# A transformer block with convolution, differential attention and product-key experts

A Trainium2 kernel in raw Bass, and a series of changes to it. Each change is traced through the code, then its result is given.

The kernel streams weight blocks through `raw`; the scalar engine casts each to `whi`, and GPSIMD or the vector engine forms the remainder `wlo`, so that the tensor engine can multiply in three passes. Blocks are counted by `raw_in`, `hi_done`, `lo_done` and `blk_done`, and results collect in `bank0` to `bank3` and the four-bank `quad`. For the last 160 tokens GPSIMD gathers expert rows into a ring of `RING` = 4 slots, and the vector engine's `dot` and `extra_dot` multiply them with the tokens, paced by `rows_in` and `rows_used`. For the earlier tokens the vector engine sums gates with `sum_gate`, and GPSIMD scatters them into a DRAM spill once `sum_ok` is high enough. Semaphores order the engines against each other, and `drain` orders dependent instructions on one engine.

## The inputs

The reference program's inputs, by name, type and shape:

~~~text
x: float32 [1, 512, 2048]
p: float32 [1, 1, 512, 256]
w_in: float32 [1, 2048, 9216]
b_gate: float32 [1, 4096]
conv_dw_w: float32 [1, 31, 1, 1024]
conv_dw_b: float32 [1, 1024]
conv_ln_g: float32 [1, 1024]
conv_ln_b: float32 [1, 1024]
conv_w_out: float32 [1, 1024, 2048]
attn_lambda_q1: float32 [1, 64]
attn_lambda_k1: float32 [1, 64]
attn_lambda_q2: float32 [1, 64]
attn_lambda_k2: float32 [1, 64]
attn_subln_g: float32 [1, 128]
attn_w_o: float32 [1, 1024, 2048]
w_out: float32 [1, 2048, 2048]
ln1_g: float32 [1, 2048]
ln1_b: float32 [1, 2048]
peer_w_q: float32 [1, 2048, 2048]
peer_sub_keys: float32 [1, 8, 2, 128, 128]
peer_u: float32 [1, 16384, 2048]
peer_v: float32 [1, 16384, 2048]
ln2_g: float32 [1, 2048]
ln2_b: float32 [1, 2048]
ple_w_proj: float32 [1, 256, 2048]
ple_w_gate: float32 [1, 2048, 2048]
ple_b_gate: float32 [1, 2048]
~~~

## The kernel

This version passes the check below. Parts that the changes do not touch are left out, as marked.

~~~python
from contextlib import ExitStack
import concourse.bass as bass
from concourse import mybir
P = 128
F32 = mybir.dt.float32
F32R = mybir.dt.float32r
U32 = mybir.dt.uint32
ALU = mybir.AluOpType
ACT = mybir.ActivationFunctionType
AX = mybir.AxisListType
D = 2048
T = 512
TT = T // P
KD = D // P
CH = 1024
NH = 8
W = 31
NK = 128
TOPK = 16
PH = 8
ALPHA = 2.0 ** 0.25
LAM0 = 0.2
EPS = 1e-5
# ... lines 24 to 41 left out
NB = B8 + 2 * U8
NU = NB // 2
AHEAD = 4
FIRST_GATE_TAIL = 3 * NH
TD = T - P
NX = 32
TU = TD - NX
NJ = P // NX
NP = PH * TOPK
NRT = 6
PRE = 8
SOFT = 3
POST = PRE + 8 * NRT
RING = 4
NXP = NP // NJ
NUP = NXP + NP
N_TOP, N_REST = 4, 4
NCAND = N_TOP * TOPK + (TOPK - N_TOP) * N_REST
V_ROWS = [(0, 0, 0, 1, 2, 2, 2, 2), (1, 1, 1, 2, 1, 2, 1, 2), (1, 2, 1, 2, 1, 2, 1, 2), (1, 2, 1, 2, 1, 2, 1, 2),
          (1, 1, 1, 2, 1, 1, 1, 2), (1, 2, 1, 2, 1, 2, 1, 2), (1, 1, 1, 1, 0, 0, 0, 0)]
V_EARLY, V_LOOPED, V_EVE, V_LAST = 4, 4, 5, 6
V_PER = sum(V_ROWS[V_LOOPED])
V_START = [sum(sum(r) for r in V_ROWS[:n]) for n in range(V_EARLY + 1)]
# ... lines 65 to 67 left out
assert V_START[V_LOOPED] % 4 == 0 and 2 * V_PER % 4 == 0 and V_START[V_EARLY - 1] >= NXP
NTG = 24
TILE_DOTS = [j % 4 != 3 for j in range(32)]
POST_DOTS = [j % 5 != 4 and j < 20 for j in range(4 * (64 - POST))]
assert sum(TILE_DOTS) == NTG and NTG * NRT + sum(POST_DOTS) == NUP and NTG % RING == 0
assert NTG < NXP <= 2 * NTG
PUTS = 3 * NP
PUT_ROW = [6 + 150 * j // PUTS for j in range(PUTS)]
SUM_BLOCKS = 200
PUT_HEADS = [(a, h) for h in range(7) for a in (0, 1)]
PUT_HEADS += [(2, 0), (0, 7), (2, 1), (1, 7)] + [(2, h) for h in range(2, 8)]
PUT_ORDER = [(a, h * TOPK + k) for a, h in PUT_HEADS for k in range(TOPK)]
assert sorted(PUT_ORDER) == [(a, n) for a in range(TD // P) for n in range(NP)]
LEAD = 2
DVE_LO = B5 + 4 * PRE
C_BIAS, C_LNG, C_LNB, C_SLOPE, NCPAR = W, W + 1, W + 2, W + 3, W + 5
V_LN1G, V_LN1B, V_LN2G, V_LN2B, V_PLEB, V_BG, V_SUB = 0, 16, 32, 48, 64, 80, 112
NPV = 113
def build(nc, ws, xT, pT, cpar, pvec, lamT, keysT, u_tab, v_tab, out):
    out2 = out.rearrange("b t d -> (b t) d")
    gate_sp = nc.dram_tensor("gate_spill", (2 * KD, P, T), F32).ap()
    eg_sp = nc.dram_tensor("expert_spill", (NK, P, 2, TU), F32).ap()
    eg_flat = eg_sp.rearrange("k p c (t o) -> (k p c t) o", o=1)
    with ExitStack() as ctx:
        def sem(name):
            return ctx.enter_context(nc.semaphore(name))
        KB = 1024
        base = 16512
        size = 212832 - 64
        ctx.enter_context(nc.sbuf_tensor("arena", [P, size // 4], F32))
        def at(name, offset, shape, dt=F32):
            n = 4
            for s in shape[1:]:
                n *= s
            assert offset + n <= size, (name, offset + n, size)
            return nc.alloc_sbuf_tensor_at(name, shape, dt, offset=base + offset)
# ... lines 104 to 127 left out
        def small(name, shape, dt=F32):
            n = 4
            for s in shape[1:]:
                n *= s
            t = at(name, c[0], shape, dt)
            c[0] += (n + 31) // 32 * 32
            return t
        ident = small("ident", [P, P])
        ones = small("ones", [P, P])
        iota = small("iota", [P, NK])
        par = small("par", [P, NH, NCPAR])
        pv = small("pv", [P, NPV])
        lamv = small("lamv", [64, 4])
        lamp = small("lamp", [64, 2])
        lame = small("lame", [P, 2])
        nlam = small("nlam", [P, 1])
        sub8 = small("sub8", [P, 1])
        eps = small("eps", [P, 1])
        gcol = small("gcol", [P, TD // P])
        sel = small("sel", [P, NX])
        o_phase = c[0]
        glu = small("glu", [P, W - 1 + T])
        sg = small("sg", [P, T])
        sc = small("sc", [P, 2, T])
        aN = small("aN", [P, T])
        cur = small("cur", [P, NCPAR])
        nmx = small("nmx", [P, 2])
# ... lines 155 to 213 left out
        pick = small("pick", [P, 2, TT, PH, TOPK])
        gn = small("gn", [P, TT, PH, TOPK])
        pab = small("pab", [P, 4, 2 * NP], U32)
        assert c[0] <= o_c
        c[0] = o_after_ln
        pabf = small("pabf", [P, 4, 2 * NP])
        pij = small("pij", [P, 2, 2 * NP])
        term = small("term", [P, 2, 2 * NP])
        assert c[0] <= o_after_ln + 8 * KB
        c[0] = o_phase
        gd = small("gd", [P, NP])
        idf = small("idf", [P, NP])
        idx = small("idx", [P, NP], U32)
        hd = small("hd", [P, NP])
        xg = small("xg", [P, 2, NXP])
        hx = small("hx", [P, NXP])
        goff = small("goff", [P, TD // P, NP], U32)
        gval = small("gval", [P, TD // P, NP])
        o_route = c[0]
        gflat = small("gflat", [P, TD // P, NP])
        gone = small("gone", [P, TD // P, NP])
        same = small("same", [P, 3, NP])
        xsrc = small("xsrc", [P, 2, NP])
        c[0] = o_route
        hg = small("hg", [P, 2, 2, 2, TU])
        wt = small("wt", [P, 2, TU])
        o_route_end = c[0]
        c[0] = max(c[0], o_after_ln + 8 * KB)
        hst = small("hst", [P, 2, TU])
# ... lines 243 to 257 left out
        ps = [ctx.enter_context(nc.psum_tensor(f"bank{i}", [P, T], F32)) for i in range(4)]
        quad = ctx.enter_context(nc.psum_tensor("quad", [P, D], F32))
# ... lines 260 to 302 left out
        zero_out = sem("zero_out")
        soft_in = sem("soft_in")
        soft_exp = sem("soft_exp")
        offs_ok = sem("offs_ok")
        sum_ok = sem("sum_ok")
        put = [sem(f"put{a}") for a in range(TD // P)]
        evac5 = sem("evac5")
        gelu_out = [sem("gelu_out0"), sem("gelu_out1")]
        hg_first = [sem(f"hg_first{i}") for i in range(2)]
        hg_in = [sem(f"hg_in{i}") for i in range(2)]
        x1t_full = sem("x1t_full")
        x1e_full = sem("x1e_full")
        x1e_ok = sem("x1e_ok")
# ... lines 316 to 345 left out
        def _(sp):
            def load_unit(u, s):
                nxt = sp.snap(u + 2)
                for half in range(2):
                    sp.wait_ge(lo_done, 2 * u + (half + 1))
                    sp.dma_start(raw[:, s, half], ws[nxt, :, half]).then_inc(raw_in[2 * s + half], 16)
# ... lines 352 to 361 left out
            with sp.Fori(0, NK // 4) as i:
# ... lines 363 to 365 left out
                sp.dma_start(eg_sp[bass.ds(k4, 4), :, 1].rearrange("k p t -> p k t"),
                             zero[:].unsqueeze(1).broadcast_to((P, 4, TU))).then_inc(zero_out, 16)
            with sp.Fori(NK // 4, (U1 + U1T) // 2) as i:
                for s in range(2):
                    load_unit(2 * i + s, s)
            def load_gates(j, s):
                j = sp.snap(j)
                sp.dma_start(gl[:, s, 0], gate_sp[j]).then_inc(gl_in[s], 16)
                sp.dma_start(gl[:, s, 1], gate_sp[j + KD]).then_inc(gl_in[s], 16)
# ... lines 375 to 387 left out
            def load_x(j, s):
                j = sp.snap(j)
                sp.dma_start(xr[:, s], xT[:, j]).then_inc(xr_in[s], 16)
# ... lines 391 to 402 left out
            def expert_loads(first, n):
                with sp.Fori(0, n) as i:
                    for s in range(2):
                        load_unit(2 * i + first + (B4 // 2 + s), s)
            def load_hg(k, s):
                k2 = sp.snap(k * 2)
                sp.dma_start(hg[:, s], eg_sp[bass.ds(k2, 2)].rearrange("k p c t -> p k c t")
                             ).then_inc(hg_in[s], 16)
# ... lines 411 to 436 left out
        def _(pool):
            nc.gpsimd.memset(ones[:], 1.0)
            nc.gpsimd.memset(eps[:], EPS)
            nc.gpsimd.memset(zero[:], 0.0)
            nc.gpsimd.iota(gcol[:], [[P, TD // P]], base=TU, channel_multiplier=1,
                           allow_small_or_imprecise_dtypes=True)
            nc.gpsimd.memset(ident[:], 0.0)
            nc.gpsimd.memset(glu[:, 0:W - 1], 0.0)
            nc.gpsimd.iota(iota[:], [[1, NK]], base=0, channel_multiplier=0,
                           allow_small_or_imprecise_dtypes=True)
            nc.gpsimd.iota(nd[:], [[1, T]], base=-(T - P), channel_multiplier=-1,
                           allow_small_or_imprecise_dtypes=True)
            pool.drain()
            nc.gpsimd.affine_select(out=ident[:], in_=ident[:], compare_op=ALU.not_equal, fill=1.0,
                                    base=0, pattern=[[-1, P]], channel_multiplier=1)
            nc.gpsimd.affine_select(out=nd[:], in_=nd[:], compare_op=ALU.is_ge, fill=-1e30,
                                    base=T - P, pattern=[[-1, T]], channel_multiplier=1)
            pool.drain().then_inc(const_ok, 1)
            def lo_part(b, s):
                pool.wait_ge(hi_done, b + 1)
                nc.gpsimd.tensor_tensor(wlo[:, s], raw[:, s // 2, s % 2], whi[:, s].bitcast(F32),
                                        ALU.subtract).then_inc(lo_done, 1)
            def lo_parts(first, n):
                with pool.Fori(0, n // 4) as i:
                    for s in range(4):
                        lo_part(4 * i + (first + s), s)
            def sum_squares(i, n):
                for k in range(1, n, 2):
                    pool.wait_ge(ln[i]["sqr"], k + 1)
                    this = sqo[i][:, k // 2 % 2]
                    if k == 1:
                        ad = nc.gpsimd.tensor_copy(sqsum[i][:], this)
                    else:
                        pool.drain()
                        ad = nc.gpsimd.tensor_tensor(sqsum[i][:], sqsum[i][:], this, ALU.add)
                    ad.then_inc(ln[i]["sqr_sum"], 1)
            def spread_picks():
                pool.wait_ge(xsrc_ok, 1)
                for j in range(NJ):
                    pool.dma_start(xg[j * NX:(j + 1) * NX], xsrc[P - NX:P, :, j * NXP:(j + 1) * NXP]
                                   ).then_inc(xg_in, 16)
            def put_gate(a, n):
                if n == 0:
                    pool.wait_ge(zero_out, 16 * NK // 4)
                if n % TOPK == 0 and n:
                    pool.wait_ge(put[a], 16 * n)
                here = slice(0, min(P, TU - a * P))
                nc.gpsimd.indirect_dma_start(
                    eg_flat, bass.IndirectOffsetOnAxis(ap=goff[here, a, n:n + 1], axis=0),
                    gval[here, a, n:n + 1], None).then_inc(put[a], 16)
            def put_gates(n):
                these = [j for j in range(PUTS) if PUT_ROW[j] == n]
                if these:
                    pool.wait_ge(sum_ok, these[-1] + 1)
                for j in these:
                    put_gate(*PUT_ORDER[j])
            def gather_u():
                for n in range(NUP):
                    if n >= RING:
                        pool.wait_ge(rows_used, n - RING + 1)
                    if n == RING // 2:
                        pool.wait_ge(offs_ok, 1)
                    at_col = xg[:, 0, n:n + 1].bitcast(U32) if n < NXP else idx[:, n - NXP:n - NXP + 1]
                    nc.gpsimd.indirect_dma_start(
                        urows[:, n % RING], None, u_tab,
                        bass.IndirectOffsetOnAxis(ap=at_col, axis=0)).then_inc(rows_in[n % RING], 16)
                    put_gates(n)
            def first_gates():
                for a in range(TD // P):
                    pool.wait_ge(put[a], 16 * NP)
                for s in range(2):
                    pool.wait_ge(gelu_out[s], 16 * 6)
                for n in range(6):
                    if n >= 2:
                        pool.wait_ge(wt_ok, 2 * n - 2)
                    pool.dma_start(hg[:, n % 2], eg_sp[2 * n:2 * n + 2].rearrange("k p c t -> p k c t")
                                   ).then_inc(hg_first[n % 2], 16)
            def gather_v():
                pool.wait_ge(blk_done, B6)
                for n in range(NUP):
                    if n >= RING:
                        pool.wait_ge(rows_used, NUP + n - RING + 1)
                    at_col = xg[:, 0, n:n + 1].bitcast(U32) if n < NXP else idx[:, n - NXP:n - NXP + 1]
                    nc.gpsimd.indirect_dma_start(
                        vrows[:, n % RING], None, v_tab,
                        bass.IndirectOffsetOnAxis(ap=at_col, axis=0)).then_inc(rows_in[n % RING], 16)
            lo_parts(0, B4 + AHEAD)
            sum_squares(1, KD)
            lo_parts(B4 + AHEAD, DVE_LO - B4 - AHEAD)
            spread_picks()
            pool.wait_ge(xg_in, 16 * NJ)
            gather_u()
            first_gates()
            gather_v()
            pool.wait_ge(lo_done, B7)
            lo_parts(B7, AHEAD)
            sum_squares(2, KD)
            lo_parts(B7 + AHEAD, NB - B7 - AHEAD)
        @block.tensor
        def _(pe):
            def three(ps_out, hi, lo, xh, xl, first, last):
                pe.matmul(ps_out, hi, xh, start=first, stop=False)
                pe.matmul(ps_out, hi, xl, start=False, stop=False)
                return pe.matmul(ps_out, lo, xh, start=False, stop=last)
            def one_block(b, s, bank, half, wait_x=None, n=T):
                pe.wait_ge(lo_done, b + 1)
                for k in range(8):
                    kk = 8 * half + k
                    if wait_x is not None:
                        pe.wait_ge(wait_x, kk + 1)
                    t = slice(k * P, (k + 1) * P)
# ... lines 548 to 550 left out
            def norm_mean(i, total):
                pe.wait_ge(ln[i]["sum"], 1)
                pe.matmul(ps_x[:], ones[:], total[:], start=True, stop=True).then_inc(ln[i]["mean"], 1)
            def first_units(b, wait_x):
                for half in range(2):
# ... lines 556 to 565 left out
            def norm_var(i, n):
                for k in range(0, n, 2):
                    pe.wait_ge(ln[i]["sqr"], k + 1)
                    pe.matmul(ps_o[:], ones[:], sqe[:, k // 2 % 2], start=(k == 0), stop=False
                              ).then_inc(ln[i]["sqr_used"], 1)
                pe.wait_ge(ln[i]["sqr_sum"], n // 2)
                pe.matmul(ps_o[:], ones[:], sqsum[i][:], start=False, stop=True).then_inc(ln[i]["sqr_used"], 1)
            def conv_var():
                pe.wait_ge(ln[0]["sqr_sum"], NH)
                pe.matmul(ps_o[:], ones[:], sqsum[0][:], start=True, stop=True).then_inc(ln[0]["sqr_used"], 1)
            pe.wait_ge(const_ok, 1)
            pe.wait_ge(lam_prod, 1)
            pe.matmul(ps_x[:, 0:2], ones[0:64, :], lamp[:], start=True, stop=True).then_inc(lam_sum, 1)
            def scores(h, b):
                if b == 0:
# ... lines 581 to 588 left out
            def turn_v(h):
                pe.wait_ge(evac1, 8 * h + 5)
                for k in range(TT):
                    mm = pe.transpose(ps_o[:, k * P:(k + 1) * P], vT[:, k * P:(k + 1) * P], ident[:])
                mm.then_inc(vtr_full, 1)
            def turn_a(h, b):
                pe.wait_ge(a_ok, 4 * h + b + 1)
                if b >= 2:
                    pe.wait_ge(aT_ok, 4 * h + b - 1)
                for k in range(b + 1):
                    mm = pe.transpose(ps_t[b % 2][:, k * P:(k + 1) * P], aN[:, k * P:(k + 1) * P], ident[:])
                mm.then_inc(t_full, 1)
# ... lines 601 to 609 left out
            def turn_o(h):
                pe.wait_ge(on_ok, h + 1)
                for k in range(TT):
                    mm = pe.transpose(ps_x[:, k * P:(k + 1) * P], on[:, k * P:(k + 1) * P], ident[:])
                mm.then_inc(oT_full, 1)
            pe.wait_ge(setup_ok, 1)
            def head(h, first=False):
                for n in range(16):
                    if n % 2 == 0:
                        pe.wait_ge(evac1, 8 * h + n // 2 + 1)
                    one_block(16 * h + n, n % 4, n // 2 % 2, n % 2,
                              wait_x=x_pair if first and n < 2 else None)
                    if n == 4:
                        scores(h, 0)
# ... lines 624 to 659 left out
            def branch_unit(j, s, wait_x=False):
                for half, (xh, xl) in enumerate(((swhi, swlo), (oThi, oTlo))):
                    pe.wait_ge(lo_done, 2 * j + (B2 + half + 1))
                    for k in range(8):
                        if wait_x and half == 0:
                            pe.wait_ge(ln[0]["lo_ok"], k + 1)
                        t = slice(k * P, (k + 1) * P)
# ... lines 667 to 677 left out
            def out_unit(j, s, first=False):
                if not first:
                    pe.wait_ge(res_ok, j - 1)
                for half in range(2):
                    one_block(2 * j + (B3 + half), 2 * s + half, s, half,
                              wait_x=mix_ok if first and s == 0 else None)
            pe.wait_ge(evac2, U2)
            out_unit(0, 0, first=True)
# ... lines 686 to 691 left out
            def key_scores(hc, s):
                pe.wait_ge(evac4, hc + 1)
                for a in range(TT):
                    mm = pe.matmul(ps_s[s][:, a * P:(a + 1) * P], qs[:, s, a * P:(a + 1) * P],
                                   keys[:, hc], start=True, stop=True)
                mm.then_inc(sc_full, 1)
# ... lines 698 to 712 left out
            with pe.Fori(2, PH) as i:
                query_pair(i)
            def expert_step(i):
                for s in range(2):
                    pe.wait_ge(evac5, i * 2 + (s + 1))
                    for half in range(2):
                        one_block(i * 4 + (B5 + 2 * s + half), 2 * s + half, s, half, n=TU)
# ... lines 720 to 729 left out
            for k in range(KD):
                mm = pe.transpose(quad[:, k * P:(k + 1) * P], res[:, k, TD:T], ident[:])
            mm.then_inc(x1t_full, 1)
            with pe.Fori(2, 64) as i:
                expert_step(i)
            def turn_rows():
                pe.wait_ge(yacc_ok, 1)
                pe.wait_ge(yx_used, 1)
                for q in range(4):
                    for k in range(4):
                        d = slice((4 * q + k) * P, (4 * q + k + 1) * P)
                        mm = pe.transpose(ps[4 + q][:, k * P:(k + 1) * P], yacc[:, d], ident[:])
                mm.then_inc(yacc_full, 1)
# ... lines 743 to 760 left out
            def sum_extra():
                pe.wait_ge(sel_ok, 1)
                pe.wait_ge(yx_ok, 1)
                for k in range(KD):
                    mm = pe.matmul(quad[:, k * NX:(k + 1) * NX], yx[:, k * P:(k + 1) * P], sel[:],
                                   start=True, stop=True)
                mm.then_inc(yx_full, 1)
# ... lines 768 to 792 left out
            def turn_y(m, s):
                pe.wait_ge(y_ok, m + 1)
                pe.wait_ge(yn_ok, m + 1)
                for a in range(TT):
                    mm = pe.transpose(ps_t[s][:, a * P:(a + 1) * P], yT[:, s, a * P:(a + 1) * P], ident[:])
                mm.then_inc(yT_full, 1)
# ... lines 799 to 817 left out
        def _(act):
            def hi_part(b, s, unit=None):
                nxt = b + AHEAD
                act.wait_ge(blk_done, b + 1)
                act.wait_ge(raw_in[s], unit)
                act.activation(whi[:, s], raw[:, s // 2, s % 2], ACT.Copy).then_inc(hi_done, 1)
            def step(b, s):
                hi_part(b, s, (b - s) * 4 + 32)
            def norm_squares(i, n, src):
                act.activation(std[:, 0:1], eps[:], ACT.Sqrt)
                for k in range(n):
                    act.wait_ge(ln[i]["cent"], k + 1)
                    if i == 0 and k >= 2:
                        act.wait_ge(ln[i]["sqr_sum"], k - 1)
                    elif k >= 4:
                        act.wait_ge(ln[i]["sqr_sum" if k % 2 else "sqr_used"], k // 2 - 1)
                    to = sqe[:, k % 2] if i == 0 else (sqo[i] if k % 2 else sqe)[:, k // 2 % 2]
                    act.activation(to, src[:, k], ACT.Square).then_inc(ln[i]["sqr"], 1)
                act.wait_ge(ln[i]["sqr_used"], 1 if i == 0 else n // 2 + 1)
                act.activation(std[:], ps_o[:], ACT.Sqrt, bias=eps[:], scale=1.0 / (n * P)
                               ).then_inc(ln[i]["std_ok"], 1)
            def norm_affine(i, n, dst, hi, func, gain, bias, between=None):
                for k in range(n):
                    if between is not None:
# ... lines 842 to 861 left out
            def softmax_exp(h, b):
                act.wait_ge(max_ok, 4 * h + b + 1)
                n = (b + 1) * P
                for m in range(2):
                    e = act.activation(sc[:, m, 0:n], sc[:, m, 0:n], ACT.Exp, bias=nmx[:, m:m + 1],
                                       accum_out=sums[:, m:m + 1])
                act.drain().then_inc(exp_ok, 1)
            def take_aT(h, b):
                act.wait_ge(t_full, 4 * h + b + 1)
                n = (b + 1) * P
                act.copy(aT[:, b % 2, 0:n], ps_t[b % 2][:, 0:n]).then_inc(aT_ok, 1)
            def take_gate(g, bank, slot):
                act.activation(gout[:, slot], ps[bank][:], ACT.Sigmoid, bias=pv[:, bass.ds(g + V_BG, 1)]
                               ).then_inc(evac1, 1)
                act.drain()
                act.dma_start(gate_sp[g], gout[:, slot]).then_inc(gate_out[slot], 16)
            def take_o(h):
                act.wait_ge(oT_full, h + 1)
                act.activation(oTf[:], ps_x[:], ACT.Copy, scale=sub8[:])
                act.drain()
                act.activation(oThi[:, h], oTf[:], ACT.Copy).then_inc(oT_hi, 1)
            def head(h, first=False):
                for n in range(16):
# ... lines 885 to 889 left out
                    if n == 3:
                        act.copy(kT[:], ps[1][:]).then_inc(evac1, 1)
                    if n == 5:
                        act.copy(vT[:], ps[0][:]).then_inc(evac1, 1)
                        softmax_exp(h, 0)
                    if n == 6:
                        act.wait_ge(vtr_full, h + 1)
                        act.copy(vn[:].rearrange("p a b -> p (a b)"), ps_o[:]).then_inc(vn_ok, 1)
                    if n == 7:
                        act.copy(glu[:, W - 1:], ps[1][:]).then_inc(evac1, 1)
                        softmax_exp(h, 1)
                    if n == 8:
# ... lines 902 to 955 left out
            with act.Fori(0, PH) as i:
                for s in range(4):
                    step(4 * i + (B4 + s), s)
                    if s % 2 == 1:
                        act.copy(qs[:, s // 2], ps[s // 2][:]).then_inc(evac4, 1)
            def expert_step(i, first=False):
                for s in range(4):
                    step(i * 4 + (B5 + s), s)
                    if s % 2 == 1:
                        u = s // 2
                        if not first:
                            act.wait_ge(gelu_out[u], i * 16)
                        act.activation(hst[:, u], ps[u][:, 0:TU], ACT.Gelu_apprx_tanh).then_inc(evac5, 1)
                        act.drain()
                        act.dma_start(eg_sp[i * 2 + u, :, 0], hst[:, u]).then_inc(gelu_out[u], 16)
            act.copy(x1e[:, :, TD:T].rearrange("p k (j t) -> p k j t", j=NJ),
                     res[:, :, TU:TD].unsqueeze(2).broadcast_to((P, KD, NJ, NX))).then_inc(x1e_ok, 1)
            expert_step(0, first=True)
            act.wait_ge(x1e_full, 1)
            act.copy(x1e[:, :, TD:T], quad[:].rearrange("p (k d) -> p k d", k=KD)).then_inc(x1e_ok, 1)
            expert_step(1)
            act.wait_ge(x1t_full, 1)
            act.copy(x1t[:, :, TD:T], quad[:].rearrange("p (k d) -> p k d", k=KD)).then_inc(x1t_ok, 1)
            with act.Fori(2, SOFT) as i:
                expert_step(i)
            act.wait_ge(soft_in, 1)
            act.activation(gn[:], gn[:], ACT.Exp).then_inc(soft_exp, 1)
            with act.Fori(SOFT, PRE + 16) as i:
                expert_step(i)
            act.wait_ge(hx_ok, 1)
# ... lines 986 to 990 left out
            def cast_weights(g, k, q):
                act.wait_ge(wt_ok, g * 8 + (k + 1))
                act.activation(xwhi[q][:, k], wt[:, k % 2], ACT.Copy).then_inc(cast_ok, 1)
            def value_steps(g, q, last=False):
                for b in range(16):
                    step(g * 16 + (B6 + b), b % 4)
                    if b % 2 == 0 and not last:
                        if b == 0:
                            cast_weights(g + 1, 0, 1 - q)
                        if b < 14:
                            cast_weights(g + 1, b // 2 + 1, 1 - q)
# ... lines 1002 to 1006 left out
            def take_e(n, banks):
                for j in range(4):
                    act.wait_ge(blk_done, (B7 + 1, B7 + 2, B7 + 7, B7 + 8)[n])
                    act.copy(eT[:, 4 * n + j], ps[banks[j]][:]).then_inc(evac7, 1)
            norm_squares(2, KD, res)
            step(B7, 0)
# ... lines 1013 to 1017 left out
            def take_y(m, s, first=False):
                act.wait_ge(yT_full, m + 1)
                if not first:
                    act.wait_ge(out_done[s], (m - s) * 8)
                act.copy(yn[:, s].rearrange("p a b -> p (a b)"), ps_t[s][:]).then_inc(yn_ok, 1)
                act.drain()
                act.dma_start(out2.rearrange("(a p) (j d) -> j p a d", p=P, d=P)[m], yn[:, s]
                              ).then_inc(out_done[s], 16)
            def ple_pair(i, first=False, last=False):
                for s in range(4):
# ... lines 1028 to 1035 left out
                    if s % 2 == 1:
                        u = s // 2
                        act.activation(sig[:, u], ps[u][:], ACT.Sigmoid,
                                       bias=pv[:, bass.ds(2 * i + (V_PLEB + u), 1)]).then_inc(evac8, 1)
            for s in range(2):
                if s == 0:
# ... lines 1042 to 1057 left out
        def _(dve):
# ... lines 1059 to 1074 left out
            def attention_weights(h, b):
# ... lines 1076 to 1082 left out
                dve.drain()
                dve.tensor_reduce(nmx[:], sc[:, :, 0:n], AX.X, ALU.max, negate=True).then_inc(max_ok, 1)
                dve.wait_ge(exp_ok, 4 * h + b + 1)
                dve.reciprocal(rcp[:], sums[:])
# ... lines 1087 to 1093 left out
                dve.scalar_tensor_tensor(aN[:, 0:n], sc[:, 0, 0:n], rcp[:, 0:1], sc[:, 1, 0:n],
                                         ALU.mult, ALU.add).then_inc(a_ok, 1)
            def o_low(h):
                dve.wait_ge(oT_hi, h + 1)
                dve.tensor_tensor(oTlo[:, h], oTf[:], oThi[:, h].bitcast(F32), ALU.subtract
                                  ).then_inc(oT_lo, 1)
# ... lines 1100 to 1133 left out
            def norm(i, n, src, after):
                dve.drain().then_inc(ln[i]["sum"], 1)
                dve.wait_ge(ln[i]["mean"], 1)
                for k in range(n):
                    dve.scalar_tensor_tensor(src[:, k], ps_x[:], -1.0 / (n * P), src[:, k],
                                             ALU.mult, ALU.add).then_inc(ln[i]["cent"], 1)
                if i == 0:
                    for k in range(n):
                        dve.wait_ge(ln[i]["sqr"], k + 1)
                        if k == 0:
                            ad = dve.tensor_copy(sqsum[0][:], sqe[:, 0])
                        else:
                            dve.drain()
                            ad = dve.tensor_tensor(sqsum[0][:], sqsum[0][:], sqe[:, k % 2], ALU.add)
                        ad.then_inc(ln[i]["sqr_sum"], 1)
                dve.wait_ge(ln[i]["std_ok"], 1)
                dve.reciprocal(rstd[:], std[:])
                dve.drain()
                for k in range(n + 1):
                    if k < n:
                        if k >= 2:
# ... lines 1155 to 1160 left out
            def after_conv(k):
                dve.tensor_tensor(swlo[:, k], conv[:, k], swhi[:, k].bitcast(F32), ALU.subtract
                                  ).then_inc(ln[0]["lo_ok"], 1)
            norm(0, NH, conv, after_conv)
            dve.wait_ge(zero_out, 16 * NK // 4)
            with dve.Fori(0, U2 // 2) as i:
                for s in range(2):
# ... lines 1168 to 1176 left out
                    dve.tensor_tensor(alo[:, 2 * i + s], mt[:], ahi[:, 2 * i + s].bitcast(F32),
                                      ALU.subtract).then_inc(mix_ok, 1)
            def residual_pair(i, first=False):
                for s in range(2):
                    dve.wait_ge(xr_in[s], 16 * i + 16)
                    dve.wait_ge(blk_done, 4 * i + (B3 + 2 * s + 2))
                    dve.scalar_tensor_tensor(res[:, 2 * i + s], xr[:, s], ALPHA, ps[s][:],
                                             ALU.mult, ALU.add).then_inc(res_ok, 1)
                    dve.drain()
                    if first and s == 0:
# ... lines 1187 to 1192 left out
            def after_ln1(k):
                dve.tensor_tensor(alo[:, k], res[:, k], ahi[:, k].bitcast(F32), ALU.subtract
                                  ).then_inc(ln[1]["lo_ok"], 1)
            norm(1, KD, res, after_ln1)
            def best16(vals, idx, a, b, free=None):
                for t in range(TT):
                    dve.max(vals[:, t, 0:8], a[:, t])
# ... lines 1200 to 1212 left out
            def add_pairs(first, n, m):
                at = first * TOPK
                dve.tensor_tensor(cand[:, :, at:at + n * m].rearrange("p t (a b) -> p t a b", a=n),
                                  top[:, 0, :, first:first + n].unsqueeze(3).broadcast_to((P, TT, n, m)),
                                  top[:, 1, :, 0:m].unsqueeze(2).broadcast_to((P, TT, n, m)), ALU.add)
            with dve.Fori(0, PH) as h:
                for cc in range(2):
                    dve.wait_ge(sc_full, 2 * h + cc + 1)
                    dve.tensor_copy(gsum[:, 0:1], ps_s[cc][:, 0:1])
                    best16(top[:, cc], topi[:, cc], ps_s[cc][:].rearrange("p (a k) -> p a k", a=TT), s4b, free=sc_free)
# ... lines 1223 to 1235 left out
            def decode(t):
                tiles = slice(t, t + 2)
                pos = bpos[:, tiles].rearrange("p t h k -> p (t h k)")
                dve.tensor_scalar(pab[:, 0], pos, 4, None, ALU.logical_shift_right)
                dve.tensor_scalar(pab[:, 1], pos, TOPK - 1, None, ALU.bitwise_and)
                dve.tensor_scalar(pab[:, 2], pos, 2, None, ALU.logical_shift_right)
                dve.tensor_scalar(pab[:, 3], pos, N_REST - 1, None, ALU.bitwise_and)
                dve.drain()
                dve.tensor_copy(pabf[:], pab[:])
                dve.drain()
                dve.tensor_scalar(pij[:, 0], pabf[:, 2], float(N_TOP * TOPK // N_REST), None, ALU.is_ge)
                dve.tensor_scalar(pabf[:, 2], pabf[:, 2], float(N_TOP * TOPK // N_REST - N_TOP), None, ALU.subtract)
                dve.drain()
                dve.tensor_tensor(pabf[:, 2:4], pabf[:, 2:4], pabf[:, 0:2], ALU.subtract)
                dve.drain()
                dve.tensor_tensor(pabf[:, 2:4], pabf[:, 2:4], pij[:, 0:1].broadcast_to((P, 2, 2 * NP)), ALU.mult)
                dve.drain()
                dve.tensor_tensor(pij[:], pabf[:, 0:2], pabf[:, 2:4], ALU.add)
                dve.drain()
                for i in range(TOPK):
                    for cc in range(2):
                        this = pick[:, cc, tiles].rearrange("p t h k -> p (t h) k")
                        dve.scalar_tensor_tensor(
                            this if i == 0 else term[:, cc].rearrange("p (r k) -> p r k", k=TOPK),
                            pij[:, cc].rearrange("p (r k) -> p r k", k=TOPK), float(i),
                            know[:, cc, tiles].rearrange("p t h k -> p (t h) k")[:, :, i:i + 1]
                            .broadcast_to((P, 2 * PH, TOPK)), ALU.is_equal, ALU.mult)
                    dve.drain()
                    if i:
                        for cc in range(2):
                            this = pick[:, cc, tiles].rearrange("p t h k -> p (t h k)")
                            dve.tensor_tensor(this, this, term[:, cc], ALU.add)
                        dve.drain()
            decode(2)
            dve.wait_ge(soft_exp, 1)
            dve.tensor_reduce(gsum[:], grows, AX.X, ALU.add)
            dve.drain()
            dve.reciprocal(grcp[:], gsum[:])
            dve.drain()
            dve.tensor_tensor(grows, grows, grcp[:].unsqueeze(2).broadcast_to((P, TT * PH, TOPK)), ALU.mult)
# ... lines 1276 to 1306 left out
            def lo_part(b, s):
                dve.wait_ge(hi_done, b + 1)
                dve.tensor_tensor(wlo[:, s], raw[:, s // 2, s % 2], whi[:, s].bitcast(F32),
                                  ALU.subtract).then_inc(lo_done, 1)
            def dot(n, m, s):
                dve.wait_ge(rows_in[s], 16 * m + 16)
                rows = urows[:, s].rearrange("p (k d) -> p k d", k=KD)
                dve.scalar_tensor_tensor(rows, rows, 1.0, x1t[:, :, TD:T], ALU.mult, ALU.mult,
                                         accum_out=hd[:, bass.ds(n, 1)]).then_inc(rows_used, 1)
            def extra_dot(n):
                dve.wait_ge(rows_in[n % RING], 16 * (n // RING) + 16)
                rows = urows[:, n % RING].rearrange("p (k d) -> p k d", k=KD)
                dve.scalar_tensor_tensor(rows, rows, 1.0, x1e[:, :, TD:T], ALU.mult, ALU.mult,
                                         accum_out=hx[:, n:n + 1]).then_inc(rows_used, 1)
                if n == NXP - 1:
                    dve.drain().then_inc(hx_ok, 1)
            def sum_gate(j):
                a, n = PUT_ORDER[j]
                here = slice(0, n // TOPK * TOPK + TOPK)
                dve.scalar_tensor_tensor(same[:, j % 3, here], gflat[:, a, here], gflat[:, a, n:n + 1], gone[:, a, here],
                                         ALU.is_equal, ALU.mult, accum_out=gval[:, a, n:n + 1]
                                         ).then_inc(sum_ok, 1)
            def sum_gates(block):
                dve.drain()
                for j in range(PUTS * block // SUM_BLOCKS, min(PUTS, PUTS * (block + 1) // SUM_BLOCKS)):
                    sum_gate(j)
            def expert_tile(t, extra=False):
                n = 0
                def next_dot():
                    nonlocal n
                    if extra and NTG * t + n < NXP:
                        extra_dot(NTG * t + n)
                    else:
                        dot(NTG * t + (n - NXP), NTG // RING * t + n // RING, n % RING)
                    n += 1
                for j, with_dot in enumerate(TILE_DOTS):
                    lo_part(32 * t + (DVE_LO + LEAD + j), (j + LEAD) % 4)
                    sum_gates(32 * t + j)
                    if with_dot:
                        next_dot()
            dve.wait_ge(x1e_ok, 2)
            dve.wait_ge(x1t_ok, 1)
            dve.wait_ge(lo_done, DVE_LO)
            for j in range(LEAD):
                lo_part(DVE_LO + j, j)
            expert_tile(0, extra=True)
            expert_tile(1, extra=True)
            expert_tile(2)
# ... lines 1355 to 1367 left out
            def weights_product(g, k, ahead=False):
                s = k // 2 % 2
                dve.drain()
                if ahead:
                    dve.wait_ge(hg_first[s], g * 32 + 16 * (k // 4 + 1))
                else:
                    dve.wait_ge(hg_in[s], g * 32 + 16 * (k // 4 - 2))
                dve.tensor_tensor(wt[:, k % 2], hg[:, s, k % 2, 0], hg[:, s, k % 2, 1], ALU.mult).then_inc(wt_ok, 1)
            def weights_low(g, k, q):
                dve.wait_ge(cast_ok, g * 8 + (k - 7))
                dve.tensor_tensor(xwlo[q][:, k], wt[:, k % 2], xwhi[q][:, k].bitcast(F32), ALU.subtract
                                  ).then_inc(w_ok, 1)
            def weights_here(k):
                weights_product(0, k, ahead=True)
                dve.drain()
                dve.tensor_copy(xwhi[0][:, k], wt[:, k % 2])
                dve.drain()
                dve.tensor_tensor(xwlo[0][:, k], wt[:, k % 2], xwhi[0][:, k].bitcast(F32), ALU.subtract
                                  ).then_inc(w_ok, 1)
            def add_rows(r, m, s):
                dve.drain()
                dve.wait_ge(rows_in[s], 16 * m + (16 + 16 * NUP // RING))
                w = hd[:, bass.ds(r - NXP, 1)]
                dve.scalar_tensor_tensor(yacc[:], vrows[:, s], w, yacc[:], ALU.mult, ALU.add
                                         ).then_inc(rows_used, 1)
            def add_early(r):
# ... lines 1394 to 1397 left out
                if n == 0:
                    dve.tensor_scalar(y[:], rows, w, None, ALU.mult).then_inc(rows_used, 1)
                else:
                    dve.scalar_tensor_tensor(y[:], rows, w, y[:], ALU.mult, ALU.add).then_inc(rows_used, 1)
                if r == NXP - 1:
                    dve.drain().then_inc(yx_ok, 1)
# ... lines 1404 to 1408 left out
            dve.wait_ge(blk_done, B6)
            dve.tensor_reduce(sel[:], ident[:].rearrange("p (j t) -> p t j", t=NX), AX.X, ALU.add).then_inc(sel_ok, 1)
            dve.wait_ge(hd_gelu, 1)
            dve.tensor_tensor(hd[:], hd[:], gd[:], ALU.mult)
            def add_values(g, q, kind, i=0):
# ... lines 1414 to 1420 left out
                for u in range(8):
# ... lines 1422 to 1432 left out
                    for n in range(2):
# ... lines 1434 to 1437 left out
                        else:
                            ad = dve.tensor_tensor(r, r, p, ALU.add)
                    ad.then_inc(evac6, 1)
                    if ahead:
                        lo_part(g * 16 + (B6 + 2 * u + 4), 2 * u % 4)
# ... lines 1443 to 1460 left out
                    if last and u == 4:
                        dve.wait_ge(p_in, 16)
                        dve.tensor_copy(phi[:], pin[:])
                        dve.drain()
                        dve.tensor_tensor(plo[:], pin[:], phi[:].bitcast(F32), ALU.subtract).then_inc(p_ok, 1)
                    if last and u == 6:
                        dve.wait_ge(yacc_full, 1)
# ... lines 1468 to 1482 left out
            def after_ln2(k):
                dve.tensor_tensor(alo[:, k], res[:, k], ahi[:, k].bitcast(F32), ALU.subtract
                                  ).then_inc(ln[2]["lo_ok"], 1)
            norm(2, KD, res, after_ln2)
            with dve.Fori(0, U8 // 2) as i:
                for s in range(2):
                    dve.wait_ge(evac8, 2 * i + s + 1)
                    dve.tensor_tensor(sig[:, s], sig[:, s], eT[:, 2 * i + s], ALU.mult)
                    dve.drain()
                    dve.tensor_tensor(yT[:, s], sig[:, s], res[:, 2 * i + s], ALU.add).then_inc(y_ok, 1)
def kernel(**inputs):
    import numpy as np
# ... lines 1495 to 1497 left out
    def units(w):
        return w.reshape(2, 8, P, -1, P).transpose(3, 2, 0, 1, 4).reshape(-1, P, 2, 1024)
# ... lines 1500 to 1514 left out
    def chunks(x):
        return x.reshape(-1, P).T
# ... lines 1517 to 1535 left out
    args = [nc.dram_tensor(n, x.shape, F32, kind="ExternalInput").ap() for n, x in arrays.items()]
    args.append(nc.dram_tensor("y", (1, T, D), F32, kind="ExternalOutput").ap())
# ... lines 1538 to 1541 left out
~~~

## The check

Each version is built for the chip and then run in the instruction-level simulator with its race detector on. The run must end, and the outputs must be finite and agree with the reference within bounds. A version can fail by a data race (a PSUM bank conflict among them), a semaphore race, a deadlock, NaN or inf, wrong values, a read of memory that it has not written, or a refusal by the build. The simulator fills memory that was never written with NaN and refuses most reads of bytes that still belong to an earlier tile.

## Change 1, to the kernel above

~~~diff
--- before.py
+++ after.py
@@ -71,13 +71,20 @@
 POST_DOTS = [j % 5 != 4 and j < 20 for j in range(4 * (64 - POST))]
 assert sum(TILE_DOTS) == NTG and NTG * NRT + sum(POST_DOTS) == NUP and NTG % RING == 0
 assert NTG < NXP <= 2 * NTG
-PUTS = 3 * NP
+LAST = TD // P - 1
+LANES = TU - LAST * P
+MOVES = LANES // NX
+NPL = NP * LANES // P
+assert LANES % NX == 0 and NP - NPL == NX and LANES + NX == P
+SUM_HEADS = [(a, h) for h in range(PH) for a in range(LAST + 1)]
+SUM_ORDER = [(a, h * TOPK + k) for a, h in SUM_HEADS for k in range(TOPK)]
+SUMS = len(SUM_ORDER)
+SUM_BLOCKS = 150
+PUT_ORDER = [(a, n) for a, n in SUM_ORDER if a < LAST] + [(LAST, n) for n in range(NPL)]
+PUTS = len(PUT_ORDER)
+PUT_SUM = [SUMS if a == LAST else SUM_ORDER.index((a, n)) + 1 for a, n in PUT_ORDER]
+TILE_PUTS = [NP] * LAST + [NPL]
 PUT_ROW = [6 + 150 * j // PUTS for j in range(PUTS)]
-SUM_BLOCKS = 200
-PUT_HEADS = [(a, h) for h in range(7) for a in (0, 1)]
-PUT_HEADS += [(2, 0), (0, 7), (2, 1), (1, 7)] + [(2, h) for h in range(2, 8)]
-PUT_ORDER = [(a, h * TOPK + k) for a, h in PUT_HEADS for k in range(TOPK)]
-assert sorted(PUT_ORDER) == [(a, n) for a in range(TD // P) for n in range(NP)]
 LEAD = 2
 DVE_LO = B5 + 4 * PRE
 C_BIAS, C_LNG, C_LNB, C_SLOPE, NCPAR = W, W + 1, W + 2, W + 3, W + 5
@@ -227,8 +234,10 @@
         hd = small("hd", [P, NP])
         xg = small("xg", [P, 2, NXP])
         hx = small("hx", [P, NXP])
+        o_gates = c[0]
         goff = small("goff", [P, TD // P, NP], U32)
         gval = small("gval", [P, TD // P, NP])
+        gates = at("gates", o_gates, [P, 2, TD // P, NP])
         o_route = c[0]
         gflat = small("gflat", [P, TD // P, NP])
         gone = small("gone", [P, TD // P, NP])
@@ -306,6 +315,7 @@
         offs_ok = sem("offs_ok")
         sum_ok = sem("sum_ok")
         put = [sem(f"put{a}") for a in range(TD // P)]
+        packed = sem("packed")
         evac5 = sem("evac5")
         gelu_out = [sem("gelu_out0"), sem("gelu_out1")]
         hg_first = [sem(f"hg_first{i}") for i in range(2)]
@@ -478,17 +488,23 @@
             def put_gate(a, n):
                 if n == 0:
                     pool.wait_ge(zero_out, 16 * NK // 4)
-                if n % TOPK == 0 and n:
+                if n % TOPK == 0 and n and a < LAST:
                     pool.wait_ge(put[a], 16 * n)
-                here = slice(0, min(P, TU - a * P))
                 nc.gpsimd.indirect_dma_start(
-                    eg_flat, bass.IndirectOffsetOnAxis(ap=goff[here, a, n:n + 1], axis=0),
-                    gval[here, a, n:n + 1], None).then_inc(put[a], 16)
+                    eg_flat, bass.IndirectOffsetOnAxis(ap=goff[:, a, n:n + 1], axis=0),
+                    gval[:, a, n:n + 1], None).then_inc(put[a], 16)
+            def pack_last():
+                for r in range(MOVES):
+                    pool.dma_start(gates[LANES:P, :, LAST, r * NX:(r + 1) * NX],
+                                   gates[r * NX:(r + 1) * NX, :, LAST, NPL:NP]).then_inc(packed, 16)
+                pool.wait_ge(packed, 16 * MOVES)
             def put_gates(n):
                 these = [j for j in range(PUTS) if PUT_ROW[j] == n]
                 if these:
-                    pool.wait_ge(sum_ok, these[-1] + 1)
+                    pool.wait_ge(sum_ok, max(PUT_SUM[j] for j in these))
                 for j in these:
+                    if PUT_ORDER[j] == (LAST, 0):
+                        pack_last()
                     put_gate(*PUT_ORDER[j])
             def gather_u():
                 for n in range(NUP):
@@ -503,7 +519,7 @@
                     put_gates(n)
             def first_gates():
                 for a in range(TD // P):
-                    pool.wait_ge(put[a], 16 * NP)
+                    pool.wait_ge(put[a], 16 * TILE_PUTS[a])
                 for s in range(2):
                     pool.wait_ge(gelu_out[s], 16 * 6)
                 for n in range(6):
@@ -1321,14 +1337,14 @@
                 if n == NXP - 1:
                     dve.drain().then_inc(hx_ok, 1)
             def sum_gate(j):
-                a, n = PUT_ORDER[j]
-                here = slice(0, n // TOPK * TOPK + TOPK)
+                a, n = SUM_ORDER[j]
+                here = slice(0, NP if a == LAST else n // TOPK * TOPK + TOPK)
                 dve.scalar_tensor_tensor(same[:, j % 3, here], gflat[:, a, here], gflat[:, a, n:n + 1], gone[:, a, here],
                                          ALU.is_equal, ALU.mult, accum_out=gval[:, a, n:n + 1]
                                          ).then_inc(sum_ok, 1)
             def sum_gates(block):
                 dve.drain()
-                for j in range(PUTS * block // SUM_BLOCKS, min(PUTS, PUTS * (block + 1) // SUM_BLOCKS)):
+                for j in range(SUMS * block // SUM_BLOCKS, min(SUMS, SUMS * (block + 1) // SUM_BLOCKS)):
                     sum_gate(j)
             def expert_tile(t, extra=False):
                 n = 0
~~~

The change has `sum_gate` form whole-row sums for the last tile, moves its columns `NPL:NP` into the lanes from `LANES` up with `pack_last`, and scatters that tile in `NPL` puts that do not wait on `put[a]`. Two things are to be checked: whether equal offsets among the last tile's unordered puts leave the right value in `eg_flat`, and whether `sum_ok` reaches each `PUT_SUM` without stalling `gather_u`.

For `LAST` = 2, `sum_gate` takes `slice(0, NP)`, so each column of `gval` holds the total of `gone` over those of all 128 columns whose `gflat` equals its own. Columns with equal offsets carry the same total, and whichever write lands leaves the right value.

`sum_gate` raises `sum_ok` 384 times, the last in block 149, which is t = 4, j = 21, after 96 + 16 = 112 dots. The threshold 384 is first awaited in row 6 + 150*256//352 = 115. Rows 0 to 115 are then issued, and those dots need only rows 0 to 111, so the count arrives.

In that row `pack_last` reads `gates[r * NX:(r + 1) * NX, :, LAST, NPL:NP]`. `gates` is a third tile placed at `o_gates` over the 3072 bytes of `goff` and `gval`. Only `pack_last` uses that name, and it writes lanes 96 up in columns below 96, never its source. The source bytes still belong to `goff` and `gval`, so the simulator refuses the first move. A chip would find the right bytes; for this read, only the simulator's rule is broken.

Verdict: it reads memory that it has not written, or goes out of bounds.

Result: the version read memory that it had not written, or went out of bounds.

~~~text
RuntimeError: Attempt to read data for sbuf tensor gates_144 (id: 102) accessed memory that's potentially conflicting with
  - goff_142 (line 110, 
~~~

## Change 2, to the kernel above

~~~diff
--- before.py
+++ after.py
@@ -1310,8 +1310,7 @@
                                   ALU.subtract).then_inc(lo_done, 1)
             def dot(n, m, s):
                 dve.wait_ge(rows_in[s], 16 * m + 16)
-                rows = urows[:, s].rearrange("p (k d) -> p k d", k=KD)
-                dve.scalar_tensor_tensor(rows, rows, 1.0, x1t[:, :, TD:T], ALU.mult, ALU.mult,
+                dve.scalar_tensor_tensor(urows[:, s], urows[:, s], 1.0, quad[:], ALU.mult, ALU.mult,
                                          accum_out=hd[:, bass.ds(n, 1)]).then_inc(rows_used, 1)
             def extra_dot(n):
                 dve.wait_ge(rows_in[n % RING], 16 * (n // RING) + 16)
@@ -1345,7 +1344,7 @@
                     if with_dot:
                         next_dot()
             dve.wait_ge(x1e_ok, 2)
-            dve.wait_ge(x1t_ok, 1)
+            dve.wait_ge(x1t_full, 1)
             dve.wait_ge(lo_done, DVE_LO)
             for j in range(LEAD):
                 lo_part(DVE_LO + j, j)
~~~

The change makes `dot` multiply `urows` by the transposed tokens directly in `quad` rather than by their copy in `x1t`, and makes the vector engine wait on `x1t_full` in place of `x1t_ok`. Two things are to be checked: whether `quad` keeps those tokens until the last `dot` has read them, and whether `x1t_full` orders every such read after the transposes that fill `quad`.

Sixteen transposes fill the 2048 columns of `quad`. The tensor engine then runs `with pe.Fori(2, 64) as i:`, whose `one_block` calls name bank 0 or 1, apart from `quad`. The next printed writers are `sum_extra`, behind `sel_ok`, and `turn_rows`, which transposes a `yacc` built by `add_rows` with weights from `hd`, the dots' own output. `sel_ok` is raised by a `tensor_reduce` that follows the dots on the vector engine's in-order queue. Blocks from `B6` on need parts that the vector engine forms after its last dot, since `POST_DOTS` places no dot from j = 20 on. The tokens stay.

`x1t_full` is raised by the last transpose. The Trainium skill's page "PSUM — Partial Sum Buffer" states that matmuls complete in program order, so the count 1 covers all sixteen. The wait stands before `expert_tile(0, extra=True)`, ahead of every `dot`.

The scalar engine also reads `quad`, before its step 2. `dve.wait_ge(lo_done, DVE_LO)` needs block B5+31 cast, which that engine does in step 6, so the two reads do not meet. Column k*128+d of `quad` matches `urows[:, s]`, and `quad` is the only PSUM input.

Verdict: it passes the check.

Result: the version passed the check.

## Change 3, to the kernel above

~~~diff
--- before.py
+++ after.py
@@ -1311,7 +1311,8 @@
             def dot(n, m, s):
                 dve.wait_ge(rows_in[s], 16 * m + 16)
                 rows = urows[:, s].rearrange("p (k d) -> p k d", k=KD)
-                dve.scalar_tensor_tensor(rows, rows, 1.0, x1t[:, :, TD:T], ALU.mult, ALU.mult,
+                tokens = x1t[:, :, TD:T] if n % 2 else quad[:].rearrange("p (k d) -> p k d", k=KD)
+                dve.scalar_tensor_tensor(rows, rows, 1.0, tokens, ALU.mult, ALU.mult,
                                          accum_out=hd[:, bass.ds(n, 1)]).then_inc(rows_used, 1)
             def extra_dot(n):
                 dve.wait_ge(rows_in[n % RING], 16 * (n // RING) + 16)
~~~

The change makes `dot` take its token operand from `x1t` when `n % 2` is nonzero and from `quad` otherwise. Two things are to be checked: whether `n % 2` gives a valid choice when the kernel is built for every `n` that `dot` receives, loop-derived values included, and whether `quad` holds the same tokens as `x1t[:, :, TD:T]` until the last `dot` that reads it.

`expert_tile` gives `dot` the number `NTG * t + (n - NXP)`, and in the same pass calls `sum_gates(32 * t + j)`, which hands `PUTS * block // SUM_BLOCKS` to Python's `range`. `range` accepts only integers, so `t` is a plain integer at build time, and `n` is counted by `n += 1` in Python. `n % 2` is therefore 0 or 1 there, and each such `dot` is built with one fixed operand. The sixteen dots after the tiles are placed by `POST_DOTS`, a Python list indexed at build time too. Both operands have shape [128, 16, 128], like `rows`, and `quad` is the only PSUM input.

The tail of `x1t` is an fp32 copy of `quad`, made by the scalar engine after `act.wait_ge(x1t_full, 1)`. `dve.wait_ge(x1t_ok, 1)` stands before the first tile, so the sixteen transposes and the scalar engine's own read of `quad` are over before any `dot`. Afterwards `expert_step` writes banks 0 and 1, and blocks from `B6` on need parts that the vector engine forms after its last dot. `sum_extra` overwrites `quad` only behind `sel_ok`, raised by a vector instruction after the dots, and `turn_rows` transposes `yacc`, which depends on the dots' `hd`. Both operands hold equal tokens throughout.

Verdict: it passes the check.

Result: the version passed the check.

## Change 4, on top of change 2

~~~diff
--- before.py
+++ after.py
@@ -71,13 +71,20 @@
 POST_DOTS = [j % 5 != 4 and j < 20 for j in range(4 * (64 - POST))]
 assert sum(TILE_DOTS) == NTG and NTG * NRT + sum(POST_DOTS) == NUP and NTG % RING == 0
 assert NTG < NXP <= 2 * NTG
-PUTS = 3 * NP
+LAST = TD // P - 1
+LANES = TU - LAST * P
+MOVES = LANES // NX
+NPL = NP * LANES // P
+assert LANES % NX == 0 and NP - NPL == NX and LANES + NX == P
+SUM_HEADS = [(a, h) for h in range(PH) for a in range(LAST + 1)]
+SUM_ORDER = [(a, h * TOPK + k) for a, h in SUM_HEADS for k in range(TOPK)]
+SUMS = len(SUM_ORDER) + NP - NPL
+SUM_BLOCKS = 150
+PUT_ORDER = [(a, n) for a, n in SUM_ORDER if a < LAST] + [(LAST, n) for n in range(NPL)]
+PUTS = len(PUT_ORDER)
+PUT_SUM = [SUMS + 1 if a == LAST else SUM_ORDER.index((a, n)) + 1 for a, n in PUT_ORDER]
+TILE_PUTS = [NP] * LAST + [NPL]
 PUT_ROW = [6 + 150 * j // PUTS for j in range(PUTS)]
-SUM_BLOCKS = 200
-PUT_HEADS = [(a, h) for h in range(7) for a in (0, 1)]
-PUT_HEADS += [(2, 0), (0, 7), (2, 1), (1, 7)] + [(2, h) for h in range(2, 8)]
-PUT_ORDER = [(a, h * TOPK + k) for a, h in PUT_HEADS for k in range(TOPK)]
-assert sorted(PUT_ORDER) == [(a, n) for a in range(TD // P) for n in range(NP)]
 LEAD = 2
 DVE_LO = B5 + 4 * PRE
 C_BIAS, C_LNG, C_LNB, C_SLOPE, NCPAR = W, W + 1, W + 2, W + 3, W + 5
@@ -86,8 +93,9 @@
 def build(nc, ws, xT, pT, cpar, pvec, lamT, keysT, u_tab, v_tab, out):
     out2 = out.rearrange("b t d -> (b t) d")
     gate_sp = nc.dram_tensor("gate_spill", (2 * KD, P, T), F32).ap()
-    eg_sp = nc.dram_tensor("expert_spill", (NK, P, 2, TU), F32).ap()
-    eg_flat = eg_sp.rearrange("k p c (t o) -> (k p c t) o", o=1)
+    eg_all = nc.dram_tensor("expert_spill", (NK * P * 2 * TU + P * NX, 1), F32).ap()
+    eg_sp = eg_all[0:NK * P * 2 * TU].rearrange("(k p c t) o -> k p c (t o)", k=NK, p=P, c=2)
+    eg_flat = eg_all
     with ExitStack() as ctx:
         def sem(name):
             return ctx.enter_context(nc.semaphore(name))
@@ -145,6 +153,7 @@
         eps = small("eps", [P, 1])
         gcol = small("gcol", [P, TD // P])
         sel = small("sel", [P, NX])
+        spare = small("spare", [P, NX])
         o_phase = c[0]
         glu = small("glu", [P, W - 1 + T])
         sg = small("sg", [P, T])
@@ -227,12 +236,14 @@
         hd = small("hd", [P, NP])
         xg = small("xg", [P, 2, NXP])
         hx = small("hx", [P, NXP])
-        goff = small("goff", [P, TD // P, NP], U32)
-        gval = small("gval", [P, TD // P, NP])
+        gates = small("gates", [P, 2, TD // P, NP])
+        goff, gval = gates[:, 0].bitcast(U32), gates[:, 1]
         o_route = c[0]
         gflat = small("gflat", [P, TD // P, NP])
         gone = small("gone", [P, TD // P, NP])
         same = small("same", [P, 3, NP])
+        twice = small("twice", [P, NX])
+        aside = small("aside", [P, NX])
         xsrc = small("xsrc", [P, 2, NP])
         c[0] = o_route
         hg = small("hg", [P, 2, 2, 2, TU])
@@ -306,6 +317,7 @@
         offs_ok = sem("offs_ok")
         sum_ok = sem("sum_ok")
         put = [sem(f"put{a}") for a in range(TD // P)]
+        packed = sem("packed")
         evac5 = sem("evac5")
         gelu_out = [sem("gelu_out0"), sem("gelu_out1")]
         hg_first = [sem(f"hg_first{i}") for i in range(2)]
@@ -440,6 +452,8 @@
             nc.gpsimd.memset(zero[:], 0.0)
             nc.gpsimd.iota(gcol[:], [[P, TD // P]], base=TU, channel_multiplier=1,
                            allow_small_or_imprecise_dtypes=True)
+            nc.gpsimd.iota(spare[:], [[1, NX]], base=NK * P * 2 * TU, channel_multiplier=NX,
+                           allow_small_or_imprecise_dtypes=True)
             nc.gpsimd.memset(ident[:], 0.0)
             nc.gpsimd.memset(glu[:, 0:W - 1], 0.0)
             nc.gpsimd.iota(iota[:], [[1, NK]], base=0, channel_multiplier=0,
@@ -480,15 +494,21 @@
                     pool.wait_ge(zero_out, 16 * NK // 4)
                 if n % TOPK == 0 and n:
                     pool.wait_ge(put[a], 16 * n)
-                here = slice(0, min(P, TU - a * P))
                 nc.gpsimd.indirect_dma_start(
-                    eg_flat, bass.IndirectOffsetOnAxis(ap=goff[here, a, n:n + 1], axis=0),
-                    gval[here, a, n:n + 1], None).then_inc(put[a], 16)
+                    eg_flat, bass.IndirectOffsetOnAxis(ap=goff[:, a, n:n + 1], axis=0),
+                    gval[:, a, n:n + 1], None).then_inc(put[a], 16)
+            def pack_last():
+                for r in range(MOVES):
+                    pool.dma_start(gates[LANES:P, :, LAST, r * NX:(r + 1) * NX],
+                                   gates[r * NX:(r + 1) * NX, :, LAST, NPL:NP]).then_inc(packed, 16)
+                pool.wait_ge(packed, 16 * MOVES)
             def put_gates(n):
                 these = [j for j in range(PUTS) if PUT_ROW[j] == n]
                 if these:
-                    pool.wait_ge(sum_ok, these[-1] + 1)
+                    pool.wait_ge(sum_ok, max(PUT_SUM[j] for j in these))
                 for j in these:
+                    if PUT_ORDER[j] == (LAST, 0):
+                        pack_last()
                     put_gate(*PUT_ORDER[j])
             def gather_u():
                 for n in range(NUP):
@@ -503,7 +523,7 @@
                     put_gates(n)
             def first_gates():
                 for a in range(TD // P):
-                    pool.wait_ge(put[a], 16 * NP)
+                    pool.wait_ge(put[a], 16 * TILE_PUTS[a])
                 for s in range(2):
                     pool.wait_ge(gelu_out[s], 16 * 6)
                 for n in range(6):
~~~

The change packs the last tile's gates into `NPL` full-width puts through `pack_last`, redefines `PUT_ORDER` and the `sum_ok` thresholds, and extends the spill tensor with spare places. Two things are to be checked: whether the increments that `sum_gate` makes bring `sum_ok` to every value in `PUT_SUM`, and whether the last tile's columns `NPL:NP` of `gval` are written before `pack_last` moves them.

`sum_gate` still takes `PUT_ORDER[j]`, and `sum_gates` still spreads `PUTS`, now 352, over 150 blocks. After block b the count is 352*(b+1)//150. `PUT_SUM` numbers the puts by `SUM_ORDER`, where each head has 48 sums: put 32h+r asks for 48h+r+1.

Row 60 holds puts 127, 128 and 129, since 150*129//352 = 54. Put 129 is h = 4, r = 1 and asks for 194. `gather_u` has issued row 60 and waits in `put_gates(60)`; row 61 comes after that wait. The vector engine's dot of row 61 is the fourteenth of tile 2, at j = 17, behind `sum_gates(81)`. By then it has made 352*82//150 = 192 sums. It waits for row 61, GPSIMD waits for two more sums, and neither moves.

The second place is also broken: the last tile's puts ask for `SUMS + 1` = 417 where 352 sums exist, and `PUT_ORDER` never has columns `NPL:NP` of that tile's `gval` summed. Those puts begin in row 115, so row 60 stops the kernel first.

Verdict: it deadlocks.

Result: the version deadlocked.

~~~text
DeadlockException: Deadlock detected!
simulate(): machine quiescent with 42 timeline(s) still parked — deadlock:
  core 0 I-13411: parked on SemWait { wait: SyncWait { sync_type: semaphore, id: 212, ant_name: Some("rows_in1"), wait_mode: sem_ge_imm, wait_value: Some(256), wait_reg: None }, receive_overhead_ns: 7 }
  core 0 I-13413: parked on DeviceAcquire { device: Engine { engine: DVE, component: WAIT_STAGE }, role: OTHER, parts: DeviceParts { mask: 65535, mode: 0 } }
  core 0 I-13414: parked on DeviceAcquire { device: Engine { engine: DVE, component: WAIT_STAGE }, role: OTHER, parts: DeviceParts { mask: 65535, mode: 0 } }
  core 0 I-15726: parked on SemWait { wait: SyncWait { sync_type: semaphore, id: 105, ant_name: Some("lo_done"), wait_mode: sem_ge_reg, wait_value: None, wait_reg: Some("SP_tmp_489") }, receive_overhead_ns: 0 }
[cut]
~~~

## Change 5, on top of change 3

~~~diff
--- before.py
+++ after.py
@@ -49,12 +49,13 @@
 NJ = P // NX
 NP = PH * TOPK
 NRT = 6
-PRE = 8
+PRE = 5
 SOFT = 3
 POST = PRE + 8 * NRT
 RING = 4
 NXP = NP // NJ
 NUP = NXP + NP
+ABOVE = 2.0 ** 23
 N_TOP, N_REST = 4, 4
 NCAND = N_TOP * TOPK + (TOPK - N_TOP) * N_REST
 V_ROWS = [(0, 0, 0, 1, 2, 2, 2, 2), (1, 1, 1, 2, 1, 2, 1, 2), (1, 2, 1, 2, 1, 2, 1, 2), (1, 2, 1, 2, 1, 2, 1, 2),
@@ -135,6 +136,7 @@
         ident = small("ident", [P, P])
         ones = small("ones", [P, P])
         iota = small("iota", [P, NK])
+        place = small("place", [P, TOPK])
         par = small("par", [P, NH, NCPAR])
         pv = small("pv", [P, NPV])
         lamv = small("lamv", [64, 4])
@@ -217,8 +219,9 @@
         assert c[0] <= o_c
         c[0] = o_after_ln
         pabf = small("pabf", [P, 4, 2 * NP])
-        pij = small("pij", [P, 2, 2 * NP])
-        term = small("term", [P, 2, 2 * NP])
+        two = small("two", [P, 2 * NP])
+        c[0] = o_after_ln
+        apart = small("apart", [P, NP, TOPK], U32)
         assert c[0] <= o_after_ln + 8 * KB
         c[0] = o_phase
         gd = small("gd", [P, NP])
@@ -447,6 +450,7 @@
             nc.gpsimd.iota(nd[:], [[1, T]], base=-(T - P), channel_multiplier=-1,
                            allow_small_or_imprecise_dtypes=True)
             pool.drain()
+            nc.gpsimd.tensor_scalar(place[:], iota[:, 0:TOPK], float(NK), ABOVE, ALU.mult, ALU.add)
             nc.gpsimd.affine_select(out=ident[:], in_=ident[:], compare_op=ALU.not_equal, fill=1.0,
                                     base=0, pattern=[[-1, P]], channel_multiplier=1)
             nc.gpsimd.affine_select(out=nd[:], in_=nd[:], compare_op=ALU.is_ge, fill=-1e30,
@@ -1243,29 +1247,36 @@
                 dve.drain()
                 dve.tensor_copy(pabf[:], pab[:])
                 dve.drain()
-                dve.tensor_scalar(pij[:, 0], pabf[:, 2], float(N_TOP * TOPK // N_REST), None, ALU.is_ge)
+                dve.tensor_scalar(two[:], pabf[:, 2], float(N_TOP * TOPK // N_REST), None, ALU.is_ge)
                 dve.tensor_scalar(pabf[:, 2], pabf[:, 2], float(N_TOP * TOPK // N_REST - N_TOP), None, ALU.subtract)
                 dve.drain()
                 dve.tensor_tensor(pabf[:, 2:4], pabf[:, 2:4], pabf[:, 0:2], ALU.subtract)
                 dve.drain()
-                dve.tensor_tensor(pabf[:, 2:4], pabf[:, 2:4], pij[:, 0:1].broadcast_to((P, 2, 2 * NP)), ALU.mult)
-                dve.drain()
-                dve.tensor_tensor(pij[:], pabf[:, 0:2], pabf[:, 2:4], ALU.add)
-                dve.drain()
-                for i in range(TOPK):
+                dve.tensor_tensor(pabf[:, 2:4], pabf[:, 2:4], two[:].unsqueeze(1).broadcast_to((P, 2, 2 * NP)), ALU.mult)
+                dve.drain()
+                dve.tensor_tensor(pabf[:, 0:2], pabf[:, 0:2], pabf[:, 2:4], ALU.add)
+                dve.drain()
+                dve.tensor_scalar(pabf[:, 0:2], pabf[:, 0:2], float(NK), None, ALU.mult)
+                dve.drain()
+                pij = pab[:, 0:2]
+                dve.tensor_copy(pij, pabf[:, 0:2])
+                dve.drain()
+                for a in range(2):
                     for cc in range(2):
-                        this = pick[:, cc, tiles].rearrange("p t h k -> p (t h) k")
-                        dve.scalar_tensor_tensor(
-                            this if i == 0 else term[:, cc].rearrange("p (r k) -> p r k", k=TOPK),
-                            pij[:, cc].rearrange("p (r k) -> p r k", k=TOPK), float(i),
-                            know[:, cc, tiles].rearrange("p t h k -> p (t h) k")[:, :, i:i + 1]
-                            .broadcast_to((P, 2 * PH, TOPK)), ALU.is_equal, ALU.mult)
-                    dve.drain()
-                    if i:
-                        for cc in range(2):
-                            this = pick[:, cc, tiles].rearrange("p t h k -> p (t h k)")
-                            dve.tensor_tensor(this, this, term[:, cc], ALU.add)
+                        row = (P, PH, TOPK, TOPK)
+                        dve.tensor_tensor(
+                            apart[:].rearrange("p (h k) i -> p h k i", k=TOPK),
+                            pij[:, cc, a * NP:a * NP + NP].rearrange("p (h k) -> p h k", k=TOPK).unsqueeze(3).broadcast_to(row),
+                            know[:, cc, t + a].bitcast(U32).unsqueeze(2).broadcast_to(row), ALU.bitwise_xor)
                         dve.drain()
+                        dve.tensor_reduce(pick[:, cc, t + a].rearrange("p h k -> p (h k)"), apart[:].bitcast(F32),
+                                          AX.X, ALU.min)
+                        dve.drain()
+                dve.tensor_scalar(pick[:, :, tiles], pick[:, :, tiles], ABOVE, None, ALU.subtract)
+                dve.drain()
+            k = know[:].rearrange("p c t h k -> p (c t h) k")
+            dve.tensor_tensor(k, k, place[:].unsqueeze(1).broadcast_to((P, 2 * TT * PH, TOPK)), ALU.add)
+            dve.drain()
             decode(2)
             dve.wait_ge(soft_exp, 1)
             dve.tensor_reduce(gsum[:], grows, AX.X, ALU.add)
~~~

The change lowers `PRE` to 5 and makes `decode` select entries of `know` by XOR with shifted positions and a minimum over `apart`, after adding `place` to `know`. Two things are to be checked: whether each minimum, less `ABOVE`, is exactly the `know` entry at the wanted position, and whether the waits on `hi_done`, `lo_done` and `hx_ok` can all be met with the new `DVE_LO` and `POST`.

`place[i]` is 2^23 + 128i, and `know`, filled in lines left out from the picks of `best16` among 128 scores, holds key numbers 0 to 127, so their sum is an exact fp32 whose low bits are 128i + key. `pij` is 128 times the position, as an integer. The XOR, exact on raw bits, gives 2^23 + 128*(i ^ pos) + key: at most 2^23 + 127 where i = pos, at least 2^23 + 128 elsewhere. The minimum less `ABOVE` is the wanted key. `apart` covers `pabf` and `two`, but the positions are in `pab` by then, and a `dve.drain()` separates each XOR, its `tensor_reduce` and the next XOR.

`DVE_LO` is now B5+20. GPSIMD supplies `lo_done` up to there; a scalar step for block b casts block b+4, so `hi_done` can reach B5+24, enough for the first parts at B5+20 to B5+22. `hx_ok` follows `extra_dot(31)`, in tile 1 at j = 9, behind the part of block B5+63. The scalar engine awaits it after step 20, with block B5+87 cast. The steps would end at 20+2+192+44 = 258 past B5, equal to 32+2+192+32, and their parts stop at `B6`, 256 past B5, as before.

Verdict: it passes the check.

Result: the version passed the check.
